# Block of recurrent mixing, feed-forward, attention and a routed expert layer

A Trainium2 kernel in raw Bass, and a series of changes to it. Each change is traced through the code, then its result is given.

The kernel runs one block over 256 tokens on five engine queues that are ordered only by semaphores: normalised projections, a recurrent mixing stage, a feed-forward stage, attention, and a two-expert routing layer. Weights stream through slots of `ring`, activations live in `arena`, and the eight PSUM banks are reused from stage to stage. The expert layer is a runtime loop of `npairs` trips, at least 16, that handles two experts per trip with 64 token slots each. In trip `p` the tensor engine runs both `gate_up` and `down` products, transposes the preceding pair's `ysb` in `out_rows`, and accumulates that pair into `ps[0]` to `ps[3]` in `scatter`, while the scalar and vector engines empty the banks. One more `out_rows` and `scatter` after the loop finish the last pair, and the vector engine then adds the four banks into `x`.

## The inputs

The reference program's inputs, by name, type and shape:

~~~text
x: float32 [1, 256, 1024]
c: float32 [1, 1024]
ctx: float32 [1, 256, 1024]
c_ctx: float32 [1024]
w_ada: float32 [1, 1024, 6144]
b_ada: float32 [1, 6144]
norm1_g: float32 [1, 1024]
w_in: float32 [1, 1024, 3616]
gdn_conv_w: float32 [1, 3, 1536]
gdn_A_log: float32 [1, 2, 4]
gdn_dt_bias: float32 [1, 2, 4]
gdn_norm_g: float32 [1, 128]
ssm_conv_w: float32 [1, 3, 1024]
ssm_conv_b: float32 [1, 1024]
ssm_A_log: float32 [1, 2, 8]
ssm_dt_bias: float32 [1, 2, 8]
ssm_D: float32 [1, 8]
ssm_norm_g: float32 [1, 512]
w_out: float32 [1, 1024, 1024]
norm2_g: float32 [1, 1024]
ffn_w_gate: float32 [1, 1024, 2816]
ffn_w_up: float32 [1, 1024, 2816]
ffn_conv_w: float32 [1, 3, 3, 2816]
ffn_conv_b: float32 [1, 2816]
ffn_w_down: float32 [1, 2816, 1024]
final_norm_g: float32 [1024]
norm1_g_2: float32 [1, 1024]
w_in_2: float32 [1, 1024, 2304]
q_norm_g_2: float32 [1, 64]
k_norm_g_2: float32 [1, 64]
out_norm_a_g_2: float32 [1, 512]
out_norm_b_g_2: float32 [1, 512]
w_out_2: float32 [1, 1024, 1024]
norm2_g_2: float32 [1, 1024]
router_group_w_2: float32 [1, 1024, 4]
router_group_b_2: float32 [1, 4]
router_expert_w_2: float32 [1, 1024, 32]
router_expert_b_2: float32 [1, 32]
w_gate_2: float32 [1, 32, 1024, 512]
w_up_2: float32 [1, 32, 1024, 512]
w_down_2: float32 [1, 32, 512, 1024]
final_norm_g_2: float32 [1024]
~~~

## The kernel

This version passes the check below. Parts that the changes do not touch are left out, as marked.

~~~python
import math
from contextlib import ExitStack
import concourse.bass as bass
from concourse import mybir
P = 128
D = 1024
L = 256
T = L // P
KD = D // P
EPS = 1e-6
GH, SH, SG, SP_ = 4, 8, 2, 64
FF = 2816
KF = FF // P
ARENA = 28600
NE, DE, SLOT = 32, 512, 64
NPAIR = NE // 2
HD = 64
SCALE = HD ** -0.5
LEVELS = 7
GRID = 64
WQ, WK, WV, WZG = 0, 512, 1024, 1536
WZS, WXS, WBC = 2064, 2576, 3088
ROWS = {}
# ... lines 24 to 28 left out
NROWS = 3 * P
assert _at <= NROWS
RV = {}
# ... lines 32 to 35 left out
NRV = _at
CO = {}
_at = 0
for _name, _n in (("ident", P), ("ones", P), ("mf", P), ("mb", P), ("lvl", 2 * LEVELS * P), ("strict", P),
                  ("iota", SLOT), ("desc", NE), ("eps", 4), ("rope", 2 * T * 2 * HD)):
    CO[_name] = _at
    _at += _n
NCO = _at
def build(nc, ap, out):
    f32, i32 = mybir.dt.float32, mybir.dt.int32
    ACT, ALU, AX = mybir.ActivationFunctionType, mybir.AluOpType, mybir.AxisListType.X
    MUL, ADD, SUB = ALU.mult, ALU.add, ALU.subtract
    stack = ExitStack()
    with stack:
        sems = {}
        def S(name):
            if name not in sems:
                sems[name] = stack.enter_context(nc.semaphore(name))
            return sems[name]
        ring = stack.enter_context(nc.sbuf_tensor("ring", [P, 6 * 4096], f32))
        A = stack.enter_context(nc.sbuf_tensor("arena", [P, ARENA], f32))
        niter_t = stack.enter_context(nc.sbuf_tensor("niter", [P, 2], i32))
        ps = [stack.enter_context(nc.psum_tensor(f"bank{i}", [P, 512], f32)) for i in range(8)]
        top = [0]
        def take(n, at=None):
            a = top[0] if at is None else at
            if at is None:
                top[0] += n
            assert a + n <= ARENA, (a, n)
            return A[:, a:a + n]
        co = take(NCO)
        C = lambda k, n: co[:, CO[k]:CO[k] + n]
# ... lines 68 to 72 left out
        V = lambda k, i, n=1: col[:, ROWS[k] + i:ROWS[k] + i + n]
        rowv = take(NRV)
        R = lambda k, n: rowv[:, RV[k]:RV[k] + n]
# ... lines 76 to 83 left out
        def lay(at, n):
            assert F0 + at + n <= ARENA, (at, n)
            return A[:, F0 + at:F0 + at + n]
        def tiles(v, t):
            return v.rearrange("p (t n) -> p t n", t=t)
# ... lines 89 to 91 left out
        BN, Z = tiles(lay(10752, 1024), 4), tiles(lay(11776, 2048), 2)
# ... lines 93 to 103 left out
        def scratch(at, n):
            return ring[:, 4 * 4096 + at:4 * 4096 + at + n]
# ... lines 106 to 119 left out
        dg = [lay(4096 + P * i, P) for i in range(2)]
        hid = tiles(lay(4608, KF * L), KF)
        fng = [lay(10240, D), lay(11264, 512)]
        tmpx = [lay(12288 + 512 * i, 512) for i in range(2)]
# ... lines 124 to 140 left out
        uT = hT2
        u2, u2T = tiles(lay(0, 2048), 2), hT2
        rw, lg = tiles(lay(2048, 288), KD), tiles(lay(2336, 72), 2)
        ra = [tiles(lay(2408 + 64 * i, 64), 2) for i in range(6)]
        rs = lay(2792, 32).rearrange("p (j t) -> p j t", t=2)
        SL, GT = tiles(lay(2824, 264), 2), tiles(lay(3088, 264), 2)
# ... lines 147 to 149 left out
        cnt = lay(4384, 40)
        xsel, hide = tiles(lay(4608, 1024), KD), [tiles(lay(5632 + 256 * i, 256), 4) for i in range(2)]
        ysb, yN = tiles(lay(6144, 1024), KD), lay(7168, D)
        def item(i):
            g, s = ROWS["gconv"], ROWS["sconv"]
# ... lines 155 to 165 left out
        def tile_of(u, d):
            step = u % 2
            return (step if d == 0 else 1 - step) + (2 if u < 2 else 0)
        def pieces(u, l):
            if u < 2:
                return {1: [(0, "e")], 3: [(1, "e")]}.get(l, [])
            return {1: [(0, "a")], 2: [(0, "b")], 3: [(0, "e"), (0, "c")], 4: [(1, "a")], 5: [(1, "b")],
                    6: [(1, "e"), (1, "c")]}.get(l, [])
        def heads(v, n, e):
            return v.rearrange("p (h e) -> p h e", h=n, e=e)
        def wide(v, n):
            return v.unsqueeze(2).to_broadcast([P, v.shape[1], n])
        def each(v, h):
            return v.unsqueeze(1).to_broadcast([P, h, v.shape[1]])
        def rope(kind, t):
            at = CO["rope"] + (kind * T + t) * 2 * HD
            return co[:, at:at + HD], co[:, at + HD:at + 2 * HD]
        def slot(s):
            return ring[:, s * 4096:(s + 1) * 4096]
        chunks = []
        def cols(w, c0, n):
            return (lambda s: slot(s)[:, 0:KD * n].rearrange("p (k n) -> p k n", k=KD),
                    w[:, c0:c0 + n].rearrange("(k p) n -> p k n", p=P))
        def rows(w, k0, nk):
            return (lambda s: slot(s)[:, 0:nk * D].rearrange("p (k n) -> p k n", k=nk),
                    w[k0 * P:(k0 + nk) * P, :].rearrange("(k p) n -> p k n", p=P))
        def add(view, done, value):
            chunks.append((view, done, value))
            return len(chunks) - 1
        ada_ch = [add(cols(ap["w_ada"], 512 * i, 512), "ada_ps", i + 1) for i in range(4)]
        proj_ch = []
        PROJ = (WK, WV, WXS, WBC, WQ, WZG, WZS)
        PEND = (4, 8, 12, 16, 20, 22, 24)
# ... lines 199 to 212 left out
        NCH = len(chunks)
        base = [len(range(s, NCH, 4)) for s in range(4)] + [0, 0]
        def arrived(pe, n):
            pe.wait_ge(S(f"loaded{n % 4}"), 16 * (n // 4 + 1))
            return chunks[n][0][0](n % 4)
        block = stack.enter_context(nc.Block())
        @block.sync
        def _(sp):
# ... lines 221 to 224 left out
            ORDER = (("e_gate", 0), ("e_up", 0), ("e_gate", 1), ("e_up", 1), ("e_down", 0), ("e_down", 1))
            def expert(e, s):
                name, j = ORDER[s]
                nk = 4 if name == "e_down" else KD
                sp.dma_start(slot(s).rearrange("p (o k n) -> p o k n", o=1, k=nk),
                             ap[name][bass.ds(2 * e + j, 1), :, :].rearrange("o (k p) n -> p o k n", p=P)) \
                    .then_inc(S(f"loaded{s}"), 16)
# ... lines 232 to 237 left out
            sp.wait_ge(S("count_ready"), 1)
            npairs = sp.value_load(niter_t[0:1, 0:1], min_val=NPAIR, max_val=4 * NPAIR)
            with sp.Fori(1, npairs) as p:
                for s, sem in enumerate(("gate_rd", "gu_ps", "gate_rd", "gu_ps", "yt_ps", "yt_ps")):
                    sp.wait_ge(S(sem), 2 * p - 1 + ORDER[s][1])
# ... lines 243 to 247 left out
        def _(g):
            def mul(o_, a, b):
                return nc.gpsimd.tensor_tensor(o_, a, b, MUL)
# ... lines 251 to 260 left out
            def piece(u, d, kind):
                t = tile_of(u, d)
                if kind == "c":
                    n = 2 * (u - 2) + d + 1
                    g.wait_ge(S("ws_exp"), n)
                    mul(Ws[:, :, :], Ws[:, :, :], each(mask[d], 8)).then_inc(S("ws_mask"), 1)
                    if n > 1:
                        g.wait_ge(S("yd_ps"), n - 1)
                    mul(heads(xdt, 8, SP_), heads(xsN[:, t, :], 8, SP_),
                        wide(dtv[:, t, 12 * d + 4:12 * d + 12], SP_)).then_inc(S("xdt_ready"), 1)
                if kind == "e":
                    n = 2 * u + d + 1
                    if n > 1:
                        g.wait_ge(S("hs_ps"), n - 1)
                    mul(heads(xde, 8, SP_), heads(xsN[:, t, :], 8, SP_),
                        wide(dtkd[:, t, 12 * d + 4:12 * d + 12], SP_)).then_inc(S("xde_ready"), 1)
            for u in range(4):
                for d in range(2):
                    g.wait_ge(S(f"nt{d}"), u + 1)
                    if u:
                        g.wait_ge(S(f"vn_ps{d}"), u)
                    for l in range(2):
                        mul(Mn[d][l], NT[d], each(lvl[d][l], 4)).then_inc(S(f"mn{d}"), 1)
                    if u >= 2:
                        mul(PT[d], PT[d], each(mask[d], 4)).then_inc(S(f"pt{d}"), 1)
                for l in range(1, LEVELS):
                    if l + 1 < LEVELS:
                        for d in range(2):
                            g.wait_ge(S(f"p_ps{d}"), u * LEVELS + l)
                            if l == 1:
                                g.wait_ge(S(f"x{d}"), u * LEVELS + 1)
                            mul(Mn[d][(l + 1) % 2], NT[d], each(lvl[d][l + 1], 4)).then_inc(S(f"mn{d}"), 1)
                    for d, kind in pieces(u, l):
                        piece(u, d, kind)
                for d in range(2 if u < 3 else 0):
                    t = tile_of(u, d)
                    g.wait_ge(S(f"mn{d}"), LEVELS * (u + 1))
                    mul(NT[d], heads(kN[:, t, :], 4, P), wide(kd[:, t, 12 * d:12 * d + 4], P)) \
                        .then_inc(S(f"kd{d}"), 1)
            for t in range(T):
                g.wait_ge(S("in2_ev"), 8 + t + 1)
            link_n = 0
            for t in range(T):
                src = pj[:, t, 768:1792]
                s4, r4 = src.rearrange("p (h a e) -> p h a e", h=16, a=2), \
                    rotb[:, t, :].rearrange("p (h a e) -> p h a e", h=16, a=2)
                cos, sin = rope(1, t)
                for a in range(2):
                    mul(r4[:, :, a, :], s4[:, :, 1 - a, :], each(sin[:, 32 * a:32 * a + 32], 16)) \
                        .then_inc(S("pool_rot"), 1)
                link_n += 2
                g.wait_ge(S("pool_rot"), link_n)
                mul(heads(src, 16, HD), heads(src, 16, HD), each(cos, 16)).then_inc(S("pool_rot"), 1)
                link_n += 1
                g.wait_ge(S("pool_rot"), link_n)
                nc.gpsimd.tensor_tensor(src, src, rotb[:, t, :], ADD).then_inc(S("rot_b"), 1)
        @block.scalar
        def _(a):
            act = nc.scalar.activation
            a.dma_start(co, ap["consts"]).then_inc(S("in_first"), 16)
            a.dma_start(craw, ap["cc"]).then_inc(S("in_first"), 16)
            a.dma_start(tiles(vecs, 3), ap["vec_rows"].rearrange("(i p) n -> p i n", p=P)).then_inc(S("in_first"), 16)
            a.dma_start(x, ap["x"].rearrange("(t p) n -> p t n", p=P)).then_inc(S("in_rest"), 16)
# ... lines 324 to 328 left out
            def rms(k, srcs, space):
                for i, s in enumerate(srcs):
                    if k or i:
                        a.wait_ge(S("rms_sq"), (2 + 2 * k if k else 0) + i)
                    act(space, s, ACT.Square, accum_out=stat[:, i:i + 1]).then_inc(S("rms_sq"), 1)
                a.wait_ge(S("rms_mean"), k + 1)
                act(rstd[:, 0:len(srcs)], stat[:, 0:len(srcs)], ACT.Sqrt).then_inc(S("rms_root"), 1)
# ... lines 336 to 344 left out
            def silu_item(i):
                n, _, _, dest = item(i)
                a.wait_ge(S("conv_v"), i + 1)
                if 7 <= i < 12:
                    a.wait_ge(S("tr_ps"), i - 6)
                act(dest, cconv[i % 2][:, 0:n], ACT.Silu).then_inc(S("item_silu"), 1)
# ... lines 351 to 367 left out
            def k_rows(i):
                a.wait_ge(S("tr_ps"), 10 + i + 1)
                act(kN[:, :, i * P:(i + 1) * P], tiles(ps[6 + i % 2][:, :], 4), ACT.Copy).then_inc(S("kn_ev"), 1)
# ... lines 371 to 405 left out
            def columns(nth, dest, scale, bias=None):
                for k in range(KD):
                    a.wait_ge(S("cols_ps"), nth * KD + k + 1)
                    act(dest[:, k, :], ps[2 + k % 2][:, 0:L], ACT.Identity, scale=scale(k),
                        bias=0.0 if bias is None else bias(k)).then_inc(S("cols_ev"), 1)
# ... lines 411 to 418 left out
            def ffn_silu(b):
                a.wait_ge(S("f_taps"), b + 1)
                if b >= 2:
                    a.wait_ge(S("f_hid"), b - 1)
                act(fs[b % 2], fa[b % 2], ACT.Silu).then_inc(S("f_silu"), 1)
# ... lines 424 to 454 left out
            for h in range(16):
                a.wait_ge(S("s_max"), h + 1)
                if h >= 2:
                    a.wait_ge(S("pt_ps"), h - 1)
                for t in range(T):
                    src = ps[h % 2][:, t * L:(t + 1) * L] if h < 8 else sc[h % 2][:, t, :]
                    act(pr[h % 2][:, t, :], src, ACT.Exp, scale=SCALE if h < 8 else 1.0,
                        bias=mx[:, h, t:t + 1], accum_out=sm[:, h, t:t + 1]).then_inc(S("s_exp"), 1)
                if h >= 1:
                    prob_rows(h - 1)
            prob_rows(15)
            a.wait_ge(S("mean"), 4)
            act(rstd[:, 0:4], stat[:, 0:4], ACT.Sqrt).then_inc(S("root"), 1)
            columns(3, uT, lambda k: V("outab", k))
            a.dma_start(rw, ap["rw"].rearrange("(k p) n -> p k n", p=P)).then_inc(S("in_rw"), 16)
            a.wait_ge(S("x_step"), 13)
            rms(4, [x[:, 0, :], x[:, 1, :]], junk)
            columns(4, u2T, lambda k: V("n2b", k))
            a.wait_ge(S("exp_arg"), 3)
            act(ra[0][:, :, 0:4], ra[0][:, :, 0:4], ACT.Exp)
            act(rs[:, 5, :], rs[:, 5, :], ACT.Exp).then_inc(S("exp_done"), 1)
            a.wait_ge(S("count_ready"), 1)
            npairs = a.value_load(niter_t[0:1, 0:1], min_val=NPAIR, max_val=4 * NPAIR)
            a.wait_ge(S("gather_ps"), 1)
            act(xsel[:, 0:4, :], tiles(ps[4][:, :], 4), ACT.Copy).then_inc(S("xsel_a"), 1)
            with a.Fori(0, npairs) as p:
                for j in range(2):
                    a.wait_ge(S("gu_ps"), 2 * p + j + 1)
                    a.wait_ge(S("hid"), 2 * p + j + 2)
                    act(sg, tiles(ps[6][:, 0:256], 4), ACT.Silu).then_inc(S("sg"), 1)
                    if j == 0:
                        a.wait_ge(S("yn_ps"), p + 1)
                        a.wait_ge(S("sc_ps"), p + 1)
                        act(yN[:, 0:512], ps[4][:, :], ACT.Copy).then_inc(S("yn_a"), 1)
                a.wait_ge(S("gather_ps"), p + 2)
                act(xsel[:, 0:4, :], tiles(ps[4][:, :], 4), ACT.Copy).then_inc(S("xsel_a"), 1)
            a.wait_ge(S("yn_ps"), npairs + 1)
            a.wait_ge(S("sc_ps"), npairs + 1)
            act(yN[:, 0:512], ps[4][:, :], ACT.Copy).then_inc(S("yn_a"), 1)
            a.wait_ge(S("x_step"), 17)
            rms(5, [x[:, 0, :], x[:, 1, :]], junk)
        @block.vector
        def _(v):
            tt, ts, stt = nc.vector.tensor_tensor, nc.vector.tensor_scalar, nc.vector.scalar_tensor_tensor
            n = [0]
            def link(ins):
                n[0] += 1
                ins.then_inc(S("dve"), 1)
                v.wait_ge(S("dve"), n[0])
            def rms(k, width=2):
                v.wait_ge(S("rms_sq"), 4 + 2 * k)
                ts(stat[:, 0:width], stat[:, 0:width], 1.0 / D, EPS, MUL, ADD).then_inc(S("rms_mean"), 1)
                v.wait_ge(S("rms_root"), k + 1)
                link(nc.vector.reciprocal(rstd[:, 0:width], rstd[:, 0:width]))
            v.wait_ge(S("one_ps"), 1)
            link(nc.vector.tensor_copy(col, ps[0][:, 0:NROWS]))
            rms(0, 4)
            for t in range(4):
                ts(xn[:, t, :], x[:, t, :] if t < 2 else ctx[:, t - 2, :], rstd[:, t:t + 1], None,
                   MUL).then_inc(S("xh"), 1)
            v.wait_ge(S("ada_ps"), 4)
            link(tt(mod[:, 0:16, :], ps[1][:, 0:32].rearrange("p (j c) -> p j c", c=2),
                    wide(V("b_ada", 0, 16), 2), ADD))
            link(ts(scale1[:, :, :], mod[:, 8:16, :], 1.0, None, ADD))
            tt(scale1[:, :, :], scale1[:, :, :], wide(V("norm1", 0, 8), 2), MUL).then_inc(S("mod"), 1)
            def rows_out(r):
                v.wait_ge(S("tr_ps"), r + 1)
                dest = vN[:, :, r * P:(r + 1) * P] if r < 4 else xsN[:, :, (r - 4) * P:(r - 3) * P] if r < 8 \
                    else BN[:, :, (r - 8) * P:(r - 7) * P]
                nc.vector.tensor_copy(dest, tiles(ps[6 + r % 2][:, :], 4)).then_inc(S("tr_ev"), 1)
# ... lines 525 to 573 left out
            def piece(u, d, kind):
                t, c = tile_of(u, d), 12 * d + 4
                if kind in "ab":
                    k = 0 if kind == "a" else 4
                    m = 2 * (2 * (u - 2) + d) + (1 if kind == "b" else 0)
                    v.wait_ge(S("wg_ps"), m + 1)
                    for h in range(4):
                        ins = ts(Ws[:, k + h, :], pD[d][:, h * P:(h + 1) * P], gc[:, t, c + k + h:c + k + h + 1], 0.0,
                                 SUB, ALU.min)
                    ins.then_inc(S("ws_arg"), 1)
                elif kind == "e":
                    m = 2 * u + d
                    if u >= 2:
                        v.wait_ge(S("yo_ps"), 2 * (u - 2) + d + 1)
                        tt(heads(yoff, 8, SP_), heads(pD[d][:, :], 8, SP_), wide(egc[:, t, c:c + 8], SP_), MUL) \
                            .then_inc(S("yo_rd"), 1)
                        v.wait_ge(S("yo_rd"), 2 * (u - 2) + d + 1)
                        if first(u, d):
                            link(tt(heads(yacc[:, t, :], 8, SP_), heads(xsN[:, t, :], 8, SP_),
                                    wide(R("ssmD", 8), SP_), MUL))
                        link(tt(yacc[:, t, :], yacc[:, t, :], yoff, ADD))
                    link(tt(heads(ht[:, d, :], 8, SP_), heads(ht[:, d, :], 8, SP_), wide(etot[:, t, c:c + 8], SP_),
                            MUL))
                    v.wait_ge(S("hs_ps"), m + 1)
                    tt(ht[:, d, :], ht[:, d, :], pD[d][:, :], ADD).then_inc(S("h_ready"), 1)
                else:
                    m = 2 * (u - 2) + d
                    v.wait_ge(S("ws_mask"), m + 1)
                    for k in range(2):
                        ins = tt(Ws[:, 4 * k:4 * k + 4, :], Ws[:, 4 * k:4 * k + 4, :], each(CBs[:, t, k, :], 4), MUL)
                    ins.then_inc(S("ws_ready"), 1)
                    v.wait_ge(S("yd_ps"), m + 1)
                    tt(yacc[:, t, :], yacc[:, t, :], pD[d][:, :], ADD).then_inc(S("yd_rd"), 1)
                    v.wait_ge(S("yd_rd"), m + 1)
            def first(u, d):
                return u == 2
# ... lines 610 to 698 left out
            def residual(name, order, gain, done):
                for i, (bank, t, c) in enumerate(order):
# ... lines 701 to 704 left out
                    else:
                        link(tt(tmpx[i % 2], ps[bank][:, :], gain[:, 512 * c:512 * c + 512], MUL))
                        tt(xs, xs, tmpx[i % 2], ADD).then_inc(S("x_step"), 1)
            residual("wo_ps", [(4 + 2 * c + t, t, c) for c in range(2) for t in range(2)], g1r, True)
            rms(1)
            for t in range(T):
                ts(xh[:, t, :], x[:, t, :], rstd[:, t:t + 1], None, MUL).then_inc(S("xh"), 1)
            def ffn_hid(b):
                v.wait_ge(S("f_silu"), b + 1)
                v.wait_ge(S("up_ps"), b + 1)
                tt(hid[:, b, :], fs[b % 2], ps[2 + b % 2][:, 0:L], MUL).then_inc(S("f_hid"), 1)
            for b in range(KF):
                v.wait_ge(S("f_mid"), b + 1)
# ... lines 718 to 733 left out
            ffn_hid(KF - 1)
            residual("down_ps", [(4 + 2 * t + c, t, c) for t in range(2) for c in range(2)], g2r, False)
            rms(2)
            v.wait_ge(S("x_step"), 8)
# ... lines 738 to 767 left out
            for h in range(16):
                v.wait_ge(S("s_ps"), h + 1)
                if h < 8:
                    link(nc.vector.tensor_reduce(mx[:, h, :], tiles(ps[h % 2][:, :], 2), AX, ALU.max, negate=True))
                    ts(mx[:, h, :], mx[:, h, :], SCALE, None, MUL).then_inc(S("s_max"), 1)
                else:
                    v.wait_ge(S("s_exp"), 2 * h - 2)
                    link(stt(sc[h % 2], tiles(ps[h % 2][:, :], 2), SCALE, bias, MUL, ADD))
                    nc.vector.tensor_reduce(mx[:, h, :], sc[h % 2], AX, ALU.max, negate=True) \
                        .then_inc(S("s_max"), 1)
            v.wait_ge(S("pv_ps"), 16)
# ... lines 779 to 790 left out
            for t in range(T):
                for m in range(2):
                    o_ = on[:, t, 512 * m:512 * m + 512]
                    ts(o_, o_, rstd[:, 2 * m + t:2 * m + t + 1], None, MUL).then_inc(S("normed"), 1)
            residual("wo2_ps", [(4 + 2 * c + t, t, c) for c in range(2) for t in range(2)], None, True)
            rms(4)
            v.wait_ge(S("x_step"), 13)
# ... lines 798 to 801 left out
            for t in range(T):
                tt(u2[:, t, :], xh[:, t, :], n2row, MUL).then_inc(S("u2"), 1)
            desc = C("desc", NE)
            def one_hot(dst, src, top, w):
# ... lines 806 to 811 left out
            def each2(row):
                return row.unsqueeze(1).to_broadcast([P, 2, row.shape[1]])
# ... lines 814 to 824 left out
            link(stt(el.rearrange("p t n -> p (t n)"), oh1.rearrange("p t n -> p (t n)"), -3e38,
                     el.rearrange("p t n -> p (t n)"), MUL, ADD))
            one_hot(oh2, el, rs[:, 2, :], NE)
            tt(rs[:, 5, :], rs[:, 2, :], rs[:, 1, :], SUB).then_inc(S("exp_arg"), 1)
            v.wait_ge(S("exp_done"), 4)
            link(nc.vector.tensor_reduce(rs[:, 3, :], ra[0][:, :, 0:4], AX, ADD))
            link(ts(rs[:, 4, :], rs[:, 5, :], 1.0, None, ADD))
            link(tt(rs[:, 3, :], rs[:, 3, :], rs[:, 4, :], MUL))
            link(nc.vector.reciprocal(rs[:, 3, :], rs[:, 3, :]))
            link(tt(rs[:, 4, :], rs[:, 3, :], rs[:, 5, :], MUL))
            flag = ra[4]
            tt(flag, oh1, oh2, ADD).then_inc(S("flag"), 1)
            link(nc.vector.memset(SL[:, :, :], -1.0))
            link(nc.vector.memset(GT[:, :, :], 0.0))
            link(tt(oh1, oh1, wide(rs[:, 3, :], NE), MUL))
            link(tt(oh2, oh2, wide(rs[:, 4, :], NE), MUL))
            v.wait_ge(S("flag"), 1)
            v.wait_ge(S("one_ps"), 6)
            link(ts(el, tiles(ps[1][:, 0:64], 2), 1.0, None, ADD))
            link(tt(el, el, flag, MUL))
            for r in range(4):
                link(ts(SL[:, :, 2 + NE * r:2 + NE * r + NE], el, -1.0 - SLOT * r, None, ADD))
                link(tt(GT[:, :, 2 + NE * r:2 + NE * r + NE], oh1, oh2, ADD))
            link(nc.vector.tensor_copy(cnt[:, 0:32], ps[1][:, 64:96]))
            link(nc.vector.tensor_reduce(cnt[:, 32:33], cnt[:, 0:32], AX, ALU.max))
            for r in range(3):
                link(ts(cnt[:, 33 + r:34 + r], cnt[:, 32:33], float(SLOT * (r + 1)), float(NPAIR), ALU.is_gt, MUL))
            link(nc.vector.tensor_reduce(cnt[:, 36:37], cnt[:, 33:36], AX, ADD))
            for e in range(2):
                nc.vector.memset(ysb[:, :, e * SLOT:(e + 1) * SLOT], 0.0).then_inc(S("ysb"), 1)
                nc.vector.memset(hide[e], 0.0).then_inc(S("hid"), 1)
            ts(niter_t[:, 0:1], cnt[:, 36:37], float(NPAIR), None, ADD).then_inc(S("count_ready"), 1)
            iota = C("iota", SLOT)
            def selection(chain, at, with_gate, name):
                chain(nc.vector.tensor_copy(cur[:, 0, :, :], SL[:, :, bass.ds(at, 2)]))
                if with_gate:
                    chain(nc.vector.tensor_copy(cur[:, 1, :, :], GT[:, :, bass.ds(at, 2)]))
                for t in range(T):
                    for e in range(2):
                        if with_gate:
                            ins = ts(gsel[:, t, e * SLOT:(e + 1) * SLOT], iota, cur[:, 0, t, e:e + 1],
                                     cur[:, 1, t, e:e + 1], ALU.is_equal, MUL)
                        else:
                            ins = ts(sel[:, t, e * SLOT:(e + 1) * SLOT], iota, cur[:, 0, t, e:e + 1], None,
                                     ALU.is_equal)
                ins.then_inc(S(name), 1)
            v.wait_ge(S("count_ready"), 1)
            npairs = v.value_load(niter_t[0:1, 0:1], min_val=NPAIR, max_val=4 * NPAIR)
            selection(link, 2, False, "sel")
            v.wait_ge(S("gather_ps"), 1)
            nc.vector.tensor_copy(xsel[:, 4:8, :], tiles(ps[5][:, :], 4)).then_inc(S("xsel_v"), 1)
            LINKS = 3
            def before(p, chain):
                selection(chain, 2 * p, True, "gsel")
            def rows_before(p):
                v.wait_ge(S("yn_ps"), p + 1)
                nc.vector.tensor_copy(yN[:, 512:1024], ps[5][:, :]).then_inc(S("yn_v"), 1)
                v.wait_ge(S("gt_ps"), p + 1)
                nc.vector.tensor_copy(gselT, ps[7][:, 0:256]).then_inc(S("gt_ev"), 1)
            with v.Fori(0, npairs) as p:
                m = [0]
                def chain(ins):
                    m[0] += 1
                    ins.then_inc(S("dve_loop"), 1)
                    v.wait_ge(S("dve_loop"), p * LINKS + m[0])
                v.wait_ge(S("sel"), p + 1)
                before(p, chain)
                v.wait_ge(S("sc_ps"), p + 1)
                v.wait_ge(S("sg"), 2 * p + 1)
                tt(hide[0], sg, tiles(ps[6][:, 256:512], 4), MUL).then_inc(S("hid"), 1)
                rows_before(p)
                v.wait_ge(S("gather_ps"), p + 1)
                v.wait_ge(S("gsel"), p + 1)
                selection(chain, 2 * p + 4, False, "sel")
                v.wait_ge(S("yt_ps"), 2 * p + 1)
                v.wait_ge(S("sg"), 2 * p + 2)
                tt(hide[1], sg, tiles(ps[6][:, 256:512], 4), MUL).then_inc(S("hid"), 1)
                nc.vector.tensor_copy(ysb[:, :, 0:SLOT], tiles(ps[7][:, :], KD)).then_inc(S("ysb"), 1)
                v.wait_ge(S("gather_ps"), p + 2)
                nc.vector.tensor_copy(xsel[:, 4:8, :], tiles(ps[5][:, :], 4)).then_inc(S("xsel_v"), 1)
                v.wait_ge(S("yt_ps"), 2 * p + 2)
                nc.vector.tensor_copy(ysb[:, :, SLOT:P], tiles(ps[7][:, :], KD)).then_inc(S("ysb"), 1)
                assert m[0] == LINKS
            v.wait_ge(S("sel"), npairs + 1)
            before(npairs, link)
            v.wait_ge(S("sc_ps"), npairs + 1)
            rows_before(npairs)
            v.wait_ge(S("sc_ps"), npairs + 2)
            for t in range(T):
                for c in range(2):
                    xs = x[:, t, 512 * c:512 * c + 512]
                    tt(xs, xs, ps[2 * t + c][:, :], ADD).then_inc(S("x_step"), 1)
            rms(5)
            v.wait_ge(S("x_step"), 17)
            for t in range(T):
                link(ts(x[:, t, :], x[:, t, :], rstd[:, t:t + 1], None, MUL))
            link(tt(x[:, 0, :], x[:, 0, :], fng2, MUL))
            tt(x[:, 1, :], x[:, 1, :], fng2, MUL).then_inc(S("out_ready"), 1)
        @block.tensor
        def _(pe):
            mm, tr = nc.tensor.matmul, nc.tensor.transpose
            pe.wait_ge(S("in_first"), 48)
            for i in range(3):
                ins = tr(ps[0][:, i * P:(i + 1) * P], vecs[:, i * P:(i + 1) * P], ident)
            ins.then_inc(S("one_ps"), 1)
            def ada(i):
                w = arrived(pe, ada_ch[i])
                for j in range(4):
                    for k in range(KD):
                        ins = mm(ps[1][:, 2 * (4 * i + j):2 * (4 * i + j) + 2], w[:, k, j * P:(j + 1) * P],
                                 csil[:, k, :], start=(k == 0), stop=(k == KD - 1))
                ins.then_inc(S("ada_ps"), 1)
            pe.wait_ge(S("c_silu"), 1)
            for i in range(4):
                ada(i)
            pe.wait_ge(S("xh"), 4)
# ... lines 941 to 993 left out
            for i in range(6):
                pe.wait_ge(S("sq_ready"), i + 1)
                if i >= 2:
                    pe.wait_ge(S("kq_root"), i - 1)
                mm(ps[2 + i % 2][:, :], ones, sqb[i % 2], start=True, stop=True).then_inc(S("sq_ps"), 1)
            pe.wait_ge(S("tr_ev"), 10)
            for i in range(4):
# ... lines 1001 to 1008 left out
            for t in range(4):
                for d in range(2):
                    mm(ps[2][:, t * 24 + d * 12:t * 24 + d * 12 + 12], mask[d], G[:, t, d * 12:d * 12 + 12],
                       start=True, stop=True)
            mm(ps[2][:, 128:224], ones, G[:, :, :].rearrange("p t n -> p (t n)"), start=True, stop=True) \
                .then_inc(S("one_ps"), 1)
            for t in range(T):
                for g in range(2):
                    ins = mm(pD[0][:, (2 * t + g) * P:(2 * t + g + 1) * P], BT[:, g, t * P:(t + 1) * P],
                             CT[:, g, t * P:(t + 1) * P], start=True, stop=True)
            ins.then_inc(S("one_ps"), 1)
            pe.wait_ge(S("gates"), 1)
# ... lines 1021 to 1024 left out
            def sums_over(bank, t, c):
                d = 0 if c < 12 else 1
                for h in range(4):
                    ins = mm(bank[:, h * P:(h + 1) * P], G[:, t, c + h:c + h + 1].to_broadcast([P, P]), mask[d],
                             start=True, stop=True)
                return ins
            def piece(u, d, kind):
                t, c = tile_of(u, d), 12 * d + 4
                if kind in "ab":
                    m = 2 * (2 * (u - 2) + d) + (1 if kind == "b" else 0)
                    if kind == "a" and m:
                        pe.wait_ge(S("yd_rd"), 2 * (u - 2) + d)
                    if kind == "a":
                        pe.wait_ge(S("h_ready"), 2 * u + (0 if d == 0 else 1))
                    else:
                        pe.wait_ge(S("ws_arg"), m)
                    sums_over(pD[d], t, c + (4 if kind == "b" else 0)).then_inc(S("wg_ps"), 1)
                elif kind == "e":
                    m = 2 * u + d
                    if m >= 2:
                        pe.wait_ge(S("h_ready"), m - 1 if u < 2 else m)
                    if u >= 2:
                        pe.wait_ge(S("ws_arg"), 2 * (2 * (u - 2) + d + 1))
                        for g in range(2):
                            ins = mm(pD[d][:, g * L:(g + 1) * L], CT[:, g, t * P:(t + 1) * P],
                                     ht[:, d, g * L:(g + 1) * L], start=True, stop=True)
                        ins.then_inc(S("yo_ps"), 1)
                        pe.wait_ge(S("yo_rd"), 2 * (u - 2) + d + 1)
                    pe.wait_ge(S("xde_ready"), m + 1)
                    for g in range(2):
                        ins = mm(pD[d][:, g * L:(g + 1) * L], BN[:, t, g * P:(g + 1) * P],
                                 xde[:, g * L:(g + 1) * L], start=True, stop=True)
                    ins.then_inc(S("hs_ps"), 1)
                else:
                    pe.wait_ge(S("h_ready"), 2 * u + d + 1)
                    pe.wait_ge(S("ws_ready"), 2 * (u - 2) + d + 1)
                    pe.wait_ge(S("xdt_ready"), 2 * (u - 2) + d + 1)
                    for h in range(8):
                        ins = mm(pD[d][:, h * SP_:(h + 1) * SP_], Ws[:, h, :], xdt[:, h * SP_:(h + 1) * SP_],
                                 start=True, stop=True)
                    ins.then_inc(S("yd_ps"), 1)
            def four(bank, left, right):
                for h in range(4):
                    ins = mm(bank[:, h * P:(h + 1) * P], left(h), right(h), start=True, stop=True)
                return ins
            for u in range(4):
# ... lines 1071 to 1124 left out
            for i in range(16):
                pe.wait_ge(S("dg"), i + 1)
                mm(ps[4 + i // 4][:, (i % 4) * P:(i % 4 + 1) * P], ones, dg[i % 2], start=True,
                   stop=True).then_inc(S("dg_ps"), 1)
            pe.wait_ge(S("cols_ev"), 8)
            pe.wait_ge(S("gain_rows"), 4)
            def token_rows(bank, w, src, t, n, name):
                for k in range(KD):
                    ins = mm(ps[bank][:, 0:n], src[:, k, t * P:(t + 1) * P], w[:, k, :], start=(k == 0),
                             stop=(k == KD - 1))
                ins.then_inc(S(name), 1)
# ... lines 1136 to 1159 left out
            for c in range(6):
                w = arrived(pe, dn_ch[c])
                for kk in range(min(4, KF - 4 * c)):
# ... lines 1163 to 1165 left out
                    for t in range(T):
                        for h in range(2):
                            ins = mm(ps[4 + 2 * t + h][:, :], hid[:, k, t * P:(t + 1) * P],
                                     w[:, kk, 512 * h:512 * h + 512], start=(k == 0), stop=(k == KF - 1))
                ins.then_inc(S("down_ps"), 1)
# ... lines 1171 to 1195 left out
            def scores(h):
                qi, ki = (h, 8 + h // 4) if h < 8 else (2 + h, 10 + h)
                if h >= 2:
                    pe.wait_ge(S("s_exp"), 2 * (h - 1))
                for t in range(T):
                    ins = mm(ps[h % 2][:, t * L:(t + 1) * L], qkT[0:HD, qi, t * P:(t + 1) * P], qkT[0:HD, ki, :],
                             start=True, stop=True)
                ins.then_inc(S("s_ps"), 1)
            def prob_rows(h):
# ... lines 1205 to 1244 left out
            flag = ra[4]
            mm(ps[1][:, 0:NE], C("strict", P), flag[:, 0, :], start=True, stop=True)
            mm(ps[1][:, NE:2 * NE], ones, flag[:, 0, :], start=True, stop=False)
            mm(ps[1][:, NE:2 * NE], C("strict", P), flag[:, 1, :], start=False, stop=True)
            mm(ps[1][:, 2 * NE:3 * NE], ones, flag[:, 0, :], start=True, stop=False)
            mm(ps[1][:, 2 * NE:3 * NE], ones, flag[:, 1, :], start=False, stop=True).then_inc(S("one_ps"), 1)
            pe.wait_ge(S("count_ready"), 1)
            npairs = pe.value_load(niter_t[0:1, 0:1], min_val=NPAIR, max_val=4 * NPAIR)
            def gather(n):
                pe.wait_ge(S("sel"), n)
                for k in range(KD):
                    for t in range(T):
                        ins = mm(ps[4 + k // 4][:, (k % 4) * P:(k % 4 + 1) * P], u2[:, t, k * P:(k + 1) * P],
                                 sel[:, t, :], start=(t == 0), stop=(t == 1))
                ins.then_inc(S("gather_ps"), 1)
            def gate_up(p, j):
                pe.wait_ge(S(f"loaded{2 * j}"), p * 16 + 16 * (base[2 * j] + 1))
                wg = slot(2 * j).rearrange("p (k n) -> p k n", k=KD)
                wu = slot(2 * j + 1).rearrange("p (k n) -> p k n", k=KD)
                for w, at, name in ((wg, 0, "gate_rd"), (wu, 256, "gu_ps")):
                    if at:
                        pe.wait_ge(S(f"loaded{2 * j + 1}"), p * 16 + 16 * (base[2 * j + 1] + 1))
                    for f in range(4):
                        for k in range(KD):
                            ins = mm(ps[6][:, at + f * SLOT:at + (f + 1) * SLOT], w[:, k, f * P:(f + 1) * P],
                                     xsel[:, k, j * SLOT:(j + 1) * SLOT], start=(k == 0), stop=(k == KD - 1))
                    ins.then_inc(S(name), 1)
            def down(p, j):
                pe.wait_ge(S(f"loaded{4 + j}"), p * 16 + 16)
                w = slot(4 + j).rearrange("p (k n) -> p k n", k=4)
                for k in range(KD):
                    for f in range(4):
                        ins = mm(ps[7][:, k * SLOT:(k + 1) * SLOT], w[:, f, k * P:(k + 1) * P], hide[j][:, f, :],
                                 start=(f == 0), stop=(f == 3))
                ins.then_inc(S("yt_ps"), 1)
            def out_rows(p):
                pe.wait_ge(S("ysb"), 2 * p + 2)
                for k in range(KD):
                    ins = tr(ps[4 + k // 4][:, (k % 4) * P:(k % 4 + 1) * P], ysb[:, k, :], ident)
                ins.then_inc(S("yn_ps"), 1)
                pe.wait_ge(S("gsel"), p + 1)
                for t in range(T):
                    ins = tr(ps[7][:, t * P:(t + 1) * P], gsel[:, t, :], ident)
                ins.then_inc(S("gt_ps"), 1)
            def scatter(p, last):
                pe.wait_ge(S("yn_a"), p + 1)
                pe.wait_ge(S("yn_v"), p + 1)
                pe.wait_ge(S("gt_ev"), p + 1)
                for t in range(T):
                    for c in range(2):
                        ins = mm(ps[2 * t + c][:, :], gselT[:, t * P:(t + 1) * P], yN[:, 512 * c:512 * c + 512],
                                 start=False, stop=last)
                ins.then_inc(S("sc_ps"), 1)
            for t in range(T):
                for c in range(2):
                    ins = mm(ps[2 * t + c][:, :], ysb[:, 0, :], u2[:, 0, 0:512], start=True, stop=False)
            ins.then_inc(S("sc_ps"), 1)
            gather(1)
            pe.wait_ge(S("xsel_a"), 1)
            with pe.Fori(0, npairs) as p:
                pe.wait_ge(S("xsel_a"), p + 1)
                pe.wait_ge(S("xsel_v"), p + 1)
                pe.wait_ge(S("hid"), 2 * p + 2)
                gate_up(p, 0)
                out_rows(p)
                pe.wait_ge(S("hid"), 2 * p + 3)
                gate_up(p, 1)
                scatter(p, False)
                down(p, 0)
                gather(p + 2)
                pe.wait_ge(S("hid"), 2 * p + 4)
                pe.wait_ge(S("ysb"), 2 * p + 3)
                down(p, 1)
            pe.wait_ge(S("xsel_a"), npairs + 1)
            pe.wait_ge(S("xsel_v"), npairs + 1)
            out_rows(npairs)
            scatter(npairs, True)
def constants():
    import numpy as np
    c = np.zeros((P, NCO), np.float32)
    j, i = np.arange(P)[:, None], np.arange(P)[None, :]
    c[:, CO["ident"]:CO["ident"] + P] = i == j
    c[:, CO["ones"]:CO["ones"] + P] = 1
    c[:, CO["mf"]:CO["mf"] + P] = i >= j
    c[:, CO["mb"]:CO["mb"] + P] = i <= j
    c[:, CO["strict"]:CO["strict"] + P] = i > j
    for lv in range(LEVELS):
        s = 2 ** lv
        m = (i // (2 * s) == j // (2 * s)) & (j % (2 * s) < s) & (i % (2 * s) >= s)
        c[:, CO["lvl"] + lv * P:CO["lvl"] + (lv + 1) * P] = m
        c[:, CO["lvl"] + (LEVELS + lv) * P:CO["lvl"] + (LEVELS + lv + 1) * P] = m.T
    c[:, CO["iota"]:CO["iota"] + SLOT] = np.arange(SLOT)
    c[:, CO["desc"]:CO["desc"] + NE] = NE - np.arange(NE)
    c[:, CO["eps"]:CO["eps"] + 4] = (EPS, EPS * P, 1.0, 0.0)
    def inv(dim):
        e = np.arange(0, dim, 2, dtype=np.float32) / np.float32(dim)
        return (np.float32(1.0) / (np.float32(10000.0) ** e)).astype(np.float32)
    tok = np.arange(L)
    row, colm = (tok // GRID).astype(np.float32), (tok % GRID).astype(np.float32)
    axial = np.concatenate([row[:, None] * inv(HD // 2), colm[:, None] * inv(HD // 2)], axis=1)
# ... lines 1345 to 1357 left out
def kernel(**inputs):
# ... lines 1359 to 1386 left out
    arrays = {n: np.ascontiguousarray(a) for n, a in arrays.items()}
    nc = _bacc.Bacc("TRN2", target_bir_lowering=False, num_devices=1)
    ap = {n: nc.dram_tensor("in_" + n, a.shape, mybir.dt.from_np(a.dtype), kind="ExternalInput").ap()
          for n, a in arrays.items()}
    out = nc.dram_tensor("out", (L, D), mybir.dt.float32, kind="ExternalOutput").ap()
# ... lines 1392 to 1395 left out
~~~

## The check

Each version is built for the chip and then run in the instruction-level simulator with its race detector on. The run must end, and the outputs must be finite and agree with the reference within bounds. A version can fail by a data race (a PSUM bank conflict among them), a semaphore race, a deadlock, NaN or inf, wrong values, a read of memory that it has not written, or a refusal by the build. The simulator fills memory that was never written with NaN and refuses most reads of bytes that still belong to an earlier tile.

## Change 1, to the kernel above

~~~diff
--- before.py
+++ after.py
@@ -480,7 +480,7 @@
             with a.Fori(0, npairs) as p:
                 for j in range(2):
                     a.wait_ge(S("gu_ps"), 2 * p + j + 1)
-                    a.wait_ge(S("hid"), 2 * p + j + 2)
+                    a.wait_ge(S("hid"), 2 * p + j)
                     act(sg, tiles(ps[6][:, 0:256], 4), ACT.Silu).then_inc(S("sg"), 1)
                     if j == 0:
                         a.wait_ge(S("yn_ps"), p + 1)
~~~

The change lowers the scalar engine's wait on `hid` before each `Silu` into `sg` in the expert loop from `2 * p + j + 2` to `2 * p + j`. Two things are to be checked: whether the vector engine's previous product has finished reading `sg` before the next `Silu` overwrites it, and whether `gu_ps` at `2 * p + j + 1` is reached only after the `hid` waits ahead of `gate_up`.

`sg` is written by the scalar engine and read by two vector products per trip, each of which increments `hid`. The two memsets of `hide` bring `hid` to 2, so the `hide[0]` product of trip `p` makes it `2 * p + 3` and the `hide[1]` product makes it `2 * p + 4`. The `Silu` with `j` equal to 0 must follow the `hide[1]` product of trip `p - 1`, count `2 * p + 2`. The one with `j` equal to 1 must follow count `2 * p + 3`. The lowered wait is two counts short of each, so it orders neither.

`gu_ps` reaches `2 * p + 1` on the last matmul of `gate_up(p, 0)`, and the tensor engine passes `pe.wait_ge(S("hid"), 2 * p + 2)` before it issues that group. `gu_ps` reaches `2 * p + 2` in `gate_up(p, 1)`, behind `pe.wait_ge(S("hid"), 2 * p + 3)`. The scalar engine's remaining wait on `gu_ps` therefore carries exactly the two counts that `sg` needs. In trip 0 the first `Silu` has no earlier product to follow. Each overwrite of `sg` stays ordered through the tensor engine.

Verdict: it passes the check.

Result: the version passed the check.

## Change 2, on top of change 1

~~~diff
--- before.py
+++ after.py
@@ -484,12 +484,11 @@
                     act(sg, tiles(ps[6][:, 0:256], 4), ACT.Silu).then_inc(S("sg"), 1)
                     if j == 0:
                         a.wait_ge(S("yn_ps"), p + 1)
-                        a.wait_ge(S("sc_ps"), p + 1)
+                        a.wait_ge(S("sc_ps"), p)
                         act(yN[:, 0:512], ps[4][:, :], ACT.Copy).then_inc(S("yn_a"), 1)
                 a.wait_ge(S("gather_ps"), p + 2)
                 act(xsel[:, 0:4, :], tiles(ps[4][:, :], 4), ACT.Copy).then_inc(S("xsel_a"), 1)
             a.wait_ge(S("yn_ps"), npairs + 1)
-            a.wait_ge(S("sc_ps"), npairs + 1)
             act(yN[:, 0:512], ps[4][:, :], ACT.Copy).then_inc(S("yn_a"), 1)
             a.wait_ge(S("x_step"), 17)
             rms(5, [x[:, 0, :], x[:, 1, :]], junk)
@@ -887,9 +886,10 @@
                     m[0] += 1
                     ins.then_inc(S("dve_loop"), 1)
                     v.wait_ge(S("dve_loop"), p * LINKS + m[0])
+                v.wait_ge(S("gt_ps"), p)
                 v.wait_ge(S("sel"), p + 1)
                 before(p, chain)
-                v.wait_ge(S("sc_ps"), p + 1)
+                v.wait_ge(S("sc_ps"), p)
                 v.wait_ge(S("sg"), 2 * p + 1)
                 tt(hide[0], sg, tiles(ps[6][:, 256:512], 4), MUL).then_inc(S("hid"), 1)
                 rows_before(p)
@@ -905,11 +905,12 @@
                 v.wait_ge(S("yt_ps"), 2 * p + 2)
                 nc.vector.tensor_copy(ysb[:, :, SLOT:P], tiles(ps[7][:, :], KD)).then_inc(S("ysb"), 1)
                 assert m[0] == LINKS
+            v.wait_ge(S("gt_ps"), npairs)
             v.wait_ge(S("sel"), npairs + 1)
             before(npairs, link)
+            v.wait_ge(S("sc_ps"), npairs)
+            rows_before(npairs)
             v.wait_ge(S("sc_ps"), npairs + 1)
-            rows_before(npairs)
-            v.wait_ge(S("sc_ps"), npairs + 2)
             for t in range(T):
                 for c in range(2):
                     xs = x[:, t, 512 * c:512 * c + 512]
@@ -1278,7 +1279,7 @@
                                  start=(f == 0), stop=(f == 3))
                 ins.then_inc(S("yt_ps"), 1)
             def out_rows(p):
-                pe.wait_ge(S("ysb"), 2 * p + 2)
+                pe.wait_ge(S("ysb"), 2 * p)
                 for k in range(KD):
                     ins = tr(ps[4 + k // 4][:, (k % 4) * P:(k % 4 + 1) * P], ysb[:, k, :], ident)
                 ins.then_inc(S("yn_ps"), 1)
~~~

The change lowers several `sc_ps` waits by one, drops the scalar engine's last one, adds `gt_ps` waits on the vector engine, and lowers the `ysb` wait in `out_rows` by two. Two things are to be checked: whether both `ysb` copies of the preceding pair have landed before `out_rows` transposes `ysb`, and whether the last `scatter` has finished before the vector engine adds `ps[0]` to `ps[3]` into `x`.

The two memsets bring `ysb` to 2. Trip `p - 1` then copies `ysb[:, :, 0:SLOT]` at count `2 * p + 1` and `ysb[:, :, SLOT:P]` at count `2 * p + 2`. `out_rows(p)` transposes `ysb[:, k, :]`, all 128 columns, so it needs `2 * p + 2`. Its new threshold is `2 * p`; at `p` equal to 1 that is 2, which the memsets alone supply.

No other tensor-engine wait covers the second half. `pe.wait_ge(S("ysb"), 2 * p + 3)` in the preceding trip covers the first copy, and `xsel_v` at `p + 1` comes from a copy that the vector engine issues between the two halves. The `hid` count precedes both, and the `loaded` waits count weight loads. The transposes read columns 64 to 127 with nothing ordering them after the vector write: a data race.

The opening matmuls make `sc_ps` 1, so the last `scatter` makes it `npairs + 2`. The adds into `x` now wait for `npairs + 1`, which `scatter(npairs - 1, False)` reaches. That second fault lies behind the loop; the race on `ysb` is met in trip 1.

Verdict: it fails with a data race.

Result: the version failed with a data race.

~~~text
RaceCondition: Single-core race (core 0)
READ(arena) without proper synchronization with prior op WRITE(arena) which is DVE instruction #805, but this READ is only synchronized with DVE instructions through #804.
Prior Instruction I-2808 : DVE TensorCopy wait:S[yt_ps]>=R[DVE_tmp_2798] out=[dt.float32@arena_set+12600:[[28600, 128], [128, 8], [1, 64]]] in=[dt.float32@bank7_set:[[512, 128], [1, 512]]]  update:S[ysb]++1
Current Instruction I-6022 :  PE Matmult wait:S[ysb]>=R[PE_tmp_5946] out=[dt.float32@bank4_set:[[512, 128], [1, 128]]] in=[dt.float32@arena_set:[[28600, 128], [1, 128]], dt.float32@arena_set+12536:[[28600, 128], [1, 128]]] start_tensor_calc=True stop_tensor_calc=True is_transpose=True tile_size=(128, 128) tile_position=(0, 0) 
~~~

## Change 3, to the kernel above

~~~diff
--- before.py
+++ after.py
@@ -489,7 +489,6 @@
                 a.wait_ge(S("gather_ps"), p + 2)
                 act(xsel[:, 0:4, :], tiles(ps[4][:, :], 4), ACT.Copy).then_inc(S("xsel_a"), 1)
             a.wait_ge(S("yn_ps"), npairs + 1)
-            a.wait_ge(S("sc_ps"), npairs + 1)
             act(yN[:, 0:512], ps[4][:, :], ACT.Copy).then_inc(S("yn_a"), 1)
             a.wait_ge(S("x_step"), 17)
             rms(5, [x[:, 0, :], x[:, 1, :]], junk)
~~~

The change removes the scalar engine's wait on `sc_ps` at `npairs + 1` after the expert loop, before its last copy of `ps[4]` into `yN[:, 0:512]`. Two things are to be checked: whether `yn_ps` at `npairs + 1` is reached only after `scatter(npairs - 1)` has finished reading `yN`, and whether `ps[4]` holds the transposes of `out_rows(npairs)` throughout that copy.

`yN[:, 0:512]` is read by `scatter(npairs - 1, False)` in the last trip and overwritten by the scalar copy after the loop. That copy still follows `a.wait_ge(S("yn_ps"), npairs + 1)`. `yn_ps` rises once per `out_rows`, so count `npairs + 1` belongs to `out_rows(npairs)`, which the tensor engine issues after the loop and hence behind that `scatter`. Its transposes are MATMULs, and the Trainium skill (TensorE: Matmul & The Clock Gate) states that MATMULs start and complete in program order. When the increment arrives, the `scatter` has completed, so its reads of `yN` are over.

`ps[4]` was last filled by `gather(npairs + 1)`, and the tensor engine waits for `xsel_a` at `npairs + 1`, the scalar copy that empties it, before `out_rows(npairs)` writes the bank. `yn_ps` rises on the transpose with `k` equal to 7, after the four into `ps[4]`. The later tensor work goes to `ps[7]` for `gsel` and to `ps[0]` to `ps[3]` in `scatter(npairs, True)`, which itself waits for `yn_a` at `npairs + 1`. Nothing writes `ps[4]` during the copy.

Verdict: it passes the check.

Result: the version passed the check.
